# A change to a kernel

A Trainium2 kernel in raw Bass. Each change is traced through the code before it is run; then its result is given, and at the end why.

## The inputs

From the reference program:

~~~python
D_MODEL = 2048
BATCH = 1
SEQ = 256
DEPTH = 1
DEC_BATCH = 8
DEC_SEQ = 8
PAST_LEN = 2048
PAGE_SIZE = 128
D_MIX = 2 * D_MODEL
D_SSM = D_MIX // 2
D_CONV = D_MIX - D_SSM
SSD_HEAD_DIM = 64
SSD_HEADS = D_SSM // SSD_HEAD_DIM
SSD_GROUPS = 4
SSD_REP = SSD_HEADS // SSD_GROUPS
SSD_STATE = 128
SSD_CONV_W = 4
SSD_CHUNK = 128
D_XBC = D_SSM + 2 * SSD_GROUPS * SSD_STATE
CONF_CONV_W = 31
D_FF = 4 * D_MODEL
Z_END = D_SSM
XBC_END = Z_END + D_XBC
DT_END = XBC_END + SSD_HEADS
N_IN = DT_END + 2 * D_CONV
EPS = 1e-6
kernel_name = "hymba_ssd_conformer_sandwich_decoder_step"
_drawn_inputs = setup_inputs
def setup_inputs(seed: int = 0) -> dict:
    key = jax.random.key(seed)
    ks = jax.random.split(key, 24)
    nrm = lambda k, s, sc: jax.random.normal(k, s, jnp.float32) * sc
    dt0 = jnp.exp(jax.random.uniform(ks[8], (DEPTH, SSD_HEADS), jnp.float32) * (math.log(0.1) - math.log(0.001)) + math.log(0.001))
    dt_bias = dt0 + jnp.log(-jnp.expm1(-dt0))
    a_log = jnp.log(jax.random.uniform(ks[9], (DEPTH, SSD_HEADS), jnp.float32, 1.0, 16.0))
    return {
        "x_prompt": nrm(ks[0], (BATCH, SEQ, D_MODEL), 1.0),
        "x_sample": nrm(ks[1], (DEC_BATCH, DEC_SEQ, D_MODEL), 1.0),
        "state_ssm": nrm(ks[2], (DEPTH, DEC_BATCH, SSD_HEADS, SSD_HEAD_DIM, SSD_STATE), 0.3),
        "state_ssd_conv": nrm(ks[3], (DEPTH, DEC_BATCH, SSD_CONV_W - 1, D_XBC), 1.0),
        "state_conformer_conv": nrm(ks[4], (DEPTH, DEC_BATCH, CONF_CONV_W - 1, D_CONV), 0.5),
        "w_in": nrm(ks[5], (DEPTH, D_MODEL, N_IN), D_MODEL ** -0.5),
        "ssd_conv_w": nrm(ks[6], (DEPTH, SSD_CONV_W, D_XBC), SSD_CONV_W ** -0.5),
        "ssd_conv_b": nrm(ks[7], (DEPTH, D_XBC), 0.02),
        "dt_bias": dt_bias,
        "a_log": a_log,
        "d_skip": 1.0 + nrm(ks[10], (DEPTH, SSD_HEADS), 0.1),
        "ssd_norm_w": 1.0 + nrm(ks[11], (DEPTH, D_SSM), 0.05),
        "conf_conv_w": nrm(ks[12], (DEPTH, CONF_CONV_W, D_CONV), CONF_CONV_W ** -0.5),
        "conf_conv_b": nrm(ks[13], (DEPTH, D_CONV), 0.02),
        "conf_norm_w": 1.0 + nrm(ks[14], (DEPTH, D_CONV), 0.05),
        "conf_norm_b": nrm(ks[15], (DEPTH, D_CONV), 0.02),
        "w_out": nrm(ks[16], (DEPTH, D_MIX, D_MODEL), D_MIX ** -0.5),
        "norm_pre_mix": 1.0 + nrm(ks[17], (DEPTH, D_MODEL), 0.05),
        "norm_post_mix": 1.0 + nrm(ks[18], (DEPTH, D_MODEL), 0.05),
        "norm_pre_mlp": 1.0 + nrm(ks[19], (DEPTH, D_MODEL), 0.05),
        "norm_post_mlp": 1.0 + nrm(ks[20], (DEPTH, D_MODEL), 0.05),
        "w_up": nrm(ks[21], (DEPTH, D_MODEL, D_FF), D_MODEL ** -0.5),
        "w_down": nrm(ks[22], (DEPTH, D_FF, D_MODEL), D_FF ** -0.5),
    }
def setup_inputs(seed=0):
    import zlib
    import numpy as np
    out = dict(_drawn_inputs(seed))
    spreads = {}
    factors = {'conf_conv_b': 3.335, 'conf_norm_b': 6.93}
    for name, (base, spread) in spreads.items():
        noise = np.random.default_rng([zlib.crc32(name.encode()), seed]).standard_normal(out[name].shape)
        drawn = base * np.exp(spread * noise) if base else spread * noise
        out[name] = __import__('jax').numpy.asarray(drawn.astype(out[name].dtype))
    for name, factor in factors.items():
        out[name] = (out[name] * factor).astype(out[name].dtype)
    return out
~~~

## The kernel

This version passes the check below. Parts that the changes do not touch are left out, as marked.

~~~python
from contextlib import ExitStack
import numpy as np
import concourse.bass as bass
from concourse import mybir
F32 = mybir.dt.float32
F32R = mybir.dt.float32r
BF16 = mybir.dt.bfloat16
ALU = mybir.AluOpType
ACT = mybir.ActivationFunctionType
ds = bass.ds
P = 128
D = 2048
NT = D // P
SEQ = 256
NB, DS = 8, 8
TOK = SEQ + NB * DS
HEADS, HD, GROUPS, STATE = 32, 64, 4, 128
D_XBC = D + 2 * GROUPS * STATE
NX = D_XBC // P
TAPS, XTAPS = 31, 4
HALO, XHALO = TAPS - 1, XTAPS - 1
# ... lines 22 to 28 stand in the diff
XPEXT = XHALO + SEQ
XSEXT = XHALO + DS
XLEN = XPEXT + NB * XSEXT
# ... lines 32 to 42 left out
class Steps:
    def __init__(self, sem):
        self.sem, self.at, self.made = sem, 0, 0
    def inc(self, ins):
        ins.then_inc(self.sem, 1)
        self.at = self.at + 1
        self.made += 1
        return self.at
# ... lines 51 to 57 left out
def build(nc, x_prompt, x_sample, state_ssm, state_ssd_conv, state_conf, w_in, ssd_conv_w, ssd_conv_b,
# ... lines 59 to 61 left out
    with ExitStack() as ctx:
        def sem(name):
            return ctx.enter_context(nc.semaphore(name))
        slab = ctx.enter_context(nc.sbuf_tensor("slab", [P, 53200], F32, align_bytes=64))
        base = (int(nc.sbuf_base) - 53200 * 4)
        cursor = [0]
        def place(name, shape, dt=F32, at=None):
            size = int(np.prod(shape[1:])) * (2 if dt == BF16 else 4)
            size = -(-size // 32) * 8
            off = cursor[0] if at is None else at
            if at is None:
                cursor[0] += size
            assert off + size <= 53200, (name, off, size)
            return nc.alloc_sbuf_tensor_at(name, shape, dt, offset=base + 4 * off)
# ... lines 76 to 98 left out
        xd = place("xd", [P, 3, P], at=sc + 2048)
# ... lines 100 to 109 left out
        par = place("par", [P, NT, NROW])
        sw = place("sw", [P, NX, XTAPS + 1])
        ident = place("ident", [P, P])
# ... lines 113 to 121 stand in the diff
        blk = place("blk", [P, NB])
        eps = place("eps", [P, 2])
        sqp = place("sqp", [P, TOK], at=cursor[0])
        rb = place("rb", [P, TOK])
        dcol = place("dcol", [HEADS, 2])
        selt = place("selt", [P, 2, HD], BF16)
# ... lines 128 to 142 left out
        dsk = place("dsk", [1, HEADS], at=sm)
        hw = place("hw", [HEADS, 8, TOK], at=ar + 18432)
        hst = place("hst", [96, TOK], at=ar + 18432 + 8 * TOK)
        hb = place("hb", [HEADS, 3, TOK], BF16, at=ar + 18432 + 9 * TOK)
        wgt = place("wgt", [P, 2, TOK], at=sm)
# ... lines 148 to 159 left out
        ps = ctx.enter_context(nc.psum_tensor("ps", [P, 8, 512], F32))
# ... lines 161 to 166 left out
        dve_step, pool_step = sem("dve_step"), sem("pool_step")
# ... lines 168 to 178 left out
        dt_act, dt_dve, dt_trans, dt_ready = sem("dt_act"), sem("dt_dve"), sem("dt_trans"), sem("dt_ready")
# ... lines 180 to 190 left out
        xst_ready, xtile_trans, xd_ready, seg_done, exp_done, mixw_done = (
            sem("xst_ready"), sem("xtile_trans"), sem("xd_ready"), sem("seg_done"), sem("exp_done"),
            sem("mixw_done"))
# ... lines 194 to 200 stand in the diff
        hout_out, pst_out = sem("hout_out"), sem("pst_out")
        gss_done, gn_mm, gn_root, gn_done = sem("gss_done"), sem("gn_mm"), sem("gn_root"), sem("gn_done")
        xr_in, acc_done, rms_mm, rms_done, t4_done, x1_done = (
# ... lines 204 to 207 left out
        def rows(w, r0):
            return w[ds(r0, D), :].rearrange("(k p) n -> p k n", p=P)
# ... lines 210 to 212 left out
        def v_prompt(t, n, lo, hi):
            return vx[:, ds(t, n), lo:hi]
        def v_sample(t, n, lo, hi):
            return vx[:, ds(t, n), PEXT:VLEN].rearrange("p n (b j) -> p n b j", b=NB)[:, :, :, lo:hi]
        def v_sample1(t, lo, hi):
            return vx[:, t, PEXT:VLEN].rearrange("p (b j) -> p b j", b=NB)[:, :, lo:hi]
        def seqs(ap):
            return ap.rearrange("p (b j) -> p b j", b=NB)
# ... lines 221 to 228 left out
        def _(sp):
# ... lines 230 to 238 left out
            def body(mat, pair0, cols, i):
                for p in range(2):
                    for kq in range(4):
                        load(mat[:, 4 * kq:4 * kq + 4, ds(cols[p] , 256)], pair0 + 2 * i + p, kq)
# ... lines 243 to 252 left out
            with sp.Fori(0, 4) as q:
                with sp.Fori(0, 4) as i:
                    body(up_k, q_up(q), (D * q + 512 * i, D * q + 512 * i + 256), i)
                with sp.Fori(0, 4) as i:
                    for p in range(2):
                        for kq in range(4):
                            load(down_k[:, q, 4 * kq:4 * kq + 4, ds(512 * i + 256 * p, 256)],
                                 q_down(q) + 2 * i + p, kq)
        @block.gpsimd
        def _(pool):
            st = Steps(pool_step)
            pool.memset(ident[:], 0.0)
            pool.memset(identb[:], 0.0)
# ... lines 266 to 274 stand in the diff
            v = st.inc(pool.memset(blk[:], 1.0))
            pool.wait_ge(pool_step, v)
            for m in (ident, identb):
# ... lines 278 to 298 stand in the diff
            pool.affine_select(out=blk[:], in_=blk[:], compare_op=ALU.is_ge, fill=0.0, base=64 + DS - 1,
                               pattern=[[DS, NB]], channel_multiplier=-1).then_inc(consts, 1)
            for h in range(2):
# ... lines 302 to 314 left out
            def gather_v(i):
# ... lines 316 to 320 left out
                for n in range(2):
                    last = pool.tensor_copy(seqs(vst[:, n, HALO:VNEW]), v_sample1(2 * i + n, HALO, SEXT))
                last.then_inc(vst_ready, 1)
            def store_v(i):
                pool.wait_ge(vtok_ready, i + 1)
                pool.dma_start(p_cc[0, 0, :, ds(256 * i, 256)], vtok[0:HALO, :]).then_inc(vout, 16)
                pool.dma_start(s_cc[0, :, HALO - DS:HALO, ds(256 * i, 256)], vtok[HALO:VNEW, :]
                               ).then_inc(vout, 16)
            def sum_tile(j):
                pool.wait_ge(conv_turn, j + 2)
                pool.wait_ge(pool_step, st.at)
                plain()
                pool.tensor_tensor(msum[:, 0:SEQ], msum[:, 0:SEQ], vx[:, j, 0:SEQ], ALU.add)
                st.inc(pool.tensor_tensor(seqs(msum[:, SEQ:TOK]), seqs(msum[:, SEQ:TOK]),
# ... lines 335 to 356 left out
            def gather_x(i, p):
# ... lines 358 to 362 left out
                for n in range(2):
                    last = pool.tensor_copy(
                        seqs(xw[:, p, n, XHALO:XNEW]), seqs(xe[:, p, n, XPEXT:XLEN])[:, :, XSEXT - XHALO:XSEXT])
                last.then_inc(xw_ready, 1)
            def store_x(i):
                pool.wait_ge(xtok_ready, i + 1)
                pool.dma_start(p_sc[0, 0, :, ds(512 * i, 512)], xtok[0:XHALO, :]).then_inc(xout, 16)
                pool.dma_start(s_sc[0].rearrange("b j d -> (b j) d")[:, ds(512 * i, 512)], xtok[XHALO:XNEW, :]
# ... lines 371 to 403 left out
            pool.wait_ge(pool_step, st.at)
# ... lines 405 to 407 left out
            def square_tile(i, j):
# ... lines 409 to 411 left out
                if j == 0:
                    st.inc(pool.tensor_tensor(gss[:, i, :], g, g, ALU.mult))
                    return
                v = st.inc(pool.tensor_tensor(sqp[:], g, g, ALU.mult))
                pool.wait_ge(pool_step, v)
                plain()
                st.inc(pool.tensor_tensor(gss[:, i, :], gss[:, i, :], sqp[:], ALU.add))
                pool.wait_ge(pool_step, st.at)
                plain()
            pool.wait_ge(act_ready, 2 * NT)
            with pool.Fori(0, 4) as i:
                st.enter(i, 0, 7)
                for j in range(4):
                    pool.tensor_copy(selt[:], sel[:, ds(8 * i + 2 * j, 2)].unsqueeze(2).to_broadcast([P, 2, HD])
                                     ).then_inc(selt_ready, 1)
                    square_tile(i, j)
                st.leave(4)
            pool.wait_ge(pool_step, st.at)
            pool.sem_inc(gss_done, 1)
            pool.wait_ge(y_done, NT)
# ... lines 432 to 435 left out
            v = st.inc(pool.memset(acc2[:], 0.0))
            pool.wait_ge(pool_step, v)
            def square_pair(t0):
                plain()
                v = st.inc(pool.tensor_tensor(sq2[:], mix[:, ds(t0, 2), :], mix[:, ds(t0, 2), :], ALU.mult))
                pool.wait_ge(pool_step, v)
                plain()
                v = st.inc(pool.tensor_tensor(acc2[:], acc2[:], sq2[:], ALU.add))
                pool.wait_ge(pool_step, v)
# ... lines 445 to 452 left out
            v = st.inc(pool.memset(acc2[:], 0.0))
            pool.wait_ge(pool_step, v)
# ... lines 455 to 460 left out
            v = st.inc(pool.memset(acc2[:], 0.0))
            pool.wait_ge(pool_step, v)
            for r in range(8):
                pool.wait_ge(read_dve, 32 + r + 1)
                v = st.inc(pool.tensor_tensor(sq2[:], ya[:, 2 * r:2 * r + 2, :], ya[:, 2 * r:2 * r + 2, :],
                                              ALU.mult))
                pool.wait_ge(pool_step, v)
                v = st.inc(pool.tensor_tensor(acc2[:], acc2[:], sq2[:], ALU.add))
                pool.wait_ge(pool_step, v)
# ... lines 470 to 474 left out
        def _(act):
            def root(out, mean_square):
                act.activation(out, mean_square, ACT.Sqrt, bias=eps[:, 0:1]).then_inc(rooted, 1)
            def expect_root():
                act.activation(eps[0:1, 1:2], eps[0:1, 0:1], ACT.Sqrt)
            def split(pair, kq, width=256):
# ... lines 481 to 483 left out
                act.activation(whi[:, kq, :, 0:width], raw[:, kq, :, 0:width], ACT.Copy).then_inc(hi_done, 1)
# ... lines 485 to 505 left out
            act.activation(ss[:, 0:3], ss[:, 0:3], ACT.Sqrt, bias=eps[:, 0:1], scale=1.0 / D).then_inc(rooted, 1)
            act.wait_ge(par_trans, 1)
            act.activation(par[:, 0:8, :], ps[:, 5, 0:8 * NROW].rearrange("p (t r) -> p t r", t=8), ACT.Copy)
            act.activation(par[:, 8:16, :], ps[:, 6, 0:8 * NROW].rearrange("p (t r) -> p t r", t=8), ACT.Copy)
            act.activation(sw[:, NT:NX, :], ps[:, 6, 360:400].rearrange("p (t r) -> p t r", t=8), ACT.Copy
                           ).then_inc(par_copied, 1)
            act.wait_ge(par_copied, 1)
            act.activation(sw[:, 0:NT, :], par[:, :, R_XW:R_XB + 1], ACT.Copy).then_inc(par_done, 1)
            act.wait_ge(rb_mm, 1)
            act.activation(rb[:], ps[:, 4, 0:TOK], ACT.Copy).then_inc(rb_done, 1)
# ... lines 516 to 518 left out
            def keep_x(t):
                act.wait_ge(x_trans, t + 1)
                act.activation(xt0[:, t, :], ps[:, t % 4, 0:TOK], ACT.Copy).then_inc(x_copied, 1)
            keep_x(0)
            for t in range(NT):
# ... lines 524 to 526 left out
                act.activation(ahi[:, t, :], t1[:, t % 2, :], ACT.Copy, scale=par[:, t, R_PREMIX:R_PREMIX + 1]
# ... lines 528 to 534 left out
            def conv_states(batch):
                act.wait_ge(xt_stored, 16)
                for t in range(2 * batch, 2 * batch + 2):
                    act.wait_ge(cst_trans, t + 1)
                    act.activation(v_sample1(t, 0, HALO), ps[:, 6 + t % 2, 0:NB * HALO].rearrange(
                        "p (b j) -> p b j", b=NB), ACT.Copy).then_inc(cst_done, 1)
            def xconv_states(h):
                act.wait_ge(sst_trans, h + 1)
                act.activation(xs[:, 12 * h:12 * h + 12, :], ps[:, 5, 0:288].rearrange("p (t r) -> p t r", t=12),
                               ACT.Copy).then_inc(sst_done, 1)
            def dt_part(c):
                if c == 0:
                    act.wait_ge(weights_used, 4)
                    act.wait_ge(dcol_in, 32)
                    act.activation(hw[:, 0, :], ps[0:HEADS, 4, 0:TOK], ACT.Identity, bias=dcol[:, 0:1]
                                   ).then_inc(dt_act, 1)
                if c == 1:
                    act.wait_ge(dt_dve, 1)
                    act.activation(hw[:, 1, :], hw[:, 2, :], ACT.Exp, scale=-1.0)
                    act.activation(dcol[:, 1:2], dcol[:, 1:2], ACT.Exp).then_inc(dt_act, 1)
                if c == 3:
                    act.wait_ge(dt_dve, 2)
                    act.activation(hw[:, 6, :], hw[:, 5, :], ACT.Exp)
# ... lines 558 to 565 stand in the diff
                    act.wait_ge(read_dve, i)
                act.activation(sg[:], gemm_bank(0), ACT.Sigmoid).then_inc(read_act, 1)
            def v_rows(i):
# ... lines 569 to 571 left out
                act.activation(vtok[:], ps[0:VNEW, 5, 0:256], ACT.Copy).then_inc(vtok_ready, 1)
            def conv_begin(j):
# ... lines 574 to 576 left out
                act.activation(vacc()[:, 0:SEQ], vx[:, j, k:k + SEQ], ACT.Identity, scale=w, bias=b)
                act.activation(seqs(vacc()[:, SEQ:TOK]), v_sample1(j, k, k + DS), ACT.Identity, scale=w,
                               bias=b).then_inc(conv_begun, 1)
# ... lines 580 to 597 left out
            def xbc_evac(i, p):
# ... lines 599 to 604 left out
                act.activation(buf[:, :, :, 0:XHALO],
                               xs[:, ds(4 * i + 2 * p, 2), :].rearrange("p n (b j) -> p n b j", b=NB), ACT.Copy)
                act.activation(xe[:, p, :, XHALO:XPEXT], ps[:, 2 * p:2 * p + 2, 0:SEQ], ACT.Copy)
                act.activation(buf[:, :, :, XHALO:XSEXT],
                               ps[:, 2 * p:2 * p + 2, SEQ:TOK].rearrange("p n (b j) -> p n b j", b=NB),
                               ACT.Copy).then_inc(read_act, 1)
                act.wait_ge(read_act, 8 + 2 * i + p + 1)
                for n in range(2):
                    t = 4 * i + 2 * p + n
                    last = act.activation(xacc(n)[:, 0:XLEN - XHALO], xe[:, p, n, XHALO:XLEN], ACT.Identity,
                                          scale=sw[:, t, XTAPS - 1:XTAPS], bias=sw[:, t, XTAPS:XTAPS + 1])
                last.then_inc(xacc_begun, 1)
            def xbc_silu(i, p):
                act.wait_ge(xconv_done, 2 * i + p + 1)
                for n in range(2):
                    t = 4 * i + 2 * p + n
                    act.activation(xb[:, t, 0:SEQ], xacc(n)[:, 0:SEQ], ACT.Silu)
                    last = act.activation(seqs(xb[:, t, SEQ:TOK]), seqs(xacc(n)[:, XPEXT:XLEN])[:, :, 0:DS],
                                          ACT.Silu)
                last.then_inc(xb_done, 1)
            def x_rows(i):
# ... lines 626 to 628 left out
                act.activation(xtok[:], ps[0:XNEW, 5, :], ACT.Copy).then_inc(xtok_ready, 1)
# ... lines 630 to 651 left out
            def z_silu(i, p):
                act.wait_ge(weights_used, 4 * (Q_Z + 2 * i + p) + 4)
                act.activation(zg[:, ds(4 * i + 2 * p, 2), :], gemm_bank(p), ACT.Silu).then_inc(read_act, 1)
# ... lines 655 to 667 left out
            def square_group(gg):
# ... lines 669 to 672 left out
                for n in range(4):
                    last = act.activation(seqs(sqb[:, n, SEQ:TOK]), v_sample1(4 * gg + n, 0, DS), ACT.Square)
# ... lines 675 to 678 left out
            for c in range(8):
                ahead(Q_Z, 3, c)
                if c == 0:
                    act.wait_ge(mean_mm, 1)
                    act.activation(rb[:], ps[:, 4, 0:TOK], ACT.Copy).then_inc(mean_done, 1)
# ... lines 684 to 690 left out
            def conf_silu(t):
                w, b = par[:, t, R_NW:R_NW + 1], par[:, t, R_NB:R_NB + 1]
                act.wait_ge(cn_done, t // 4 + 1)
                act.activation(vx[:, t, 0:SEQ], vx[:, t, 0:SEQ], ACT.Silu, bias=b, scale=w)
                act.activation(v_sample1(t, 0, DS), v_sample1(t, 0, DS), ACT.Silu, bias=b, scale=w
# ... lines 696 to 700 left out
            def stage_x(T):
                if not (isinstance(T, int) and T == 0):
                    act.wait_ge(xtile_trans, T)
                act.activation(xst[:], xb[:, T, :], ACT.Copy).then_inc(xst_ready, 1)
            def stage_b(i):
                if not (isinstance(i, int) and i == 0):
                    act.wait_ge(cb_done, i)
                act.activation(bt[:], xb[:, NT + i, :], ACT.Copy).then_inc(bt_ready, 1)
# ... lines 709 to 711 left out
            def store_h(T):
                act.wait_ge(hnew_done, T + 1)
                act.dma_start(s_ssm[0].rearrange("b (t e) p n -> (e p) t b n", e=2)[:, T], hout[:]
                              ).then_inc(hout_out, 16)
# ... lines 716 to 721 stand in the diff
                    first = isinstance(i, int) and i == 0 and j == 0
                    ahead(Q_WC, i, 2 * j)
                    if j == 0:
# ... lines 725 to 734 stand in the diff
                                   ).then_inc(h0t_ready, 1)
                    if not first:
                        act.wait_ge(hnew_done, T)
                    if not (final and j == 3):
                        load_h0(T + 1, (j + 1) % 2)
                    ahead(Q_WC, i, 2 * j + 1)
                    act.wait_ge(ecb_mm, T + 1)
# ... lines 742 to 749 stand in the diff
                        p = j // 2
                        act.wait_ge(weights_used, 4 * (Q_WC + 2 * i + p) + 4)
                        act.activation(mix[:, ds(4 * i + 2 * p, 2), :], gemm_bank(0), ACT.Copy
# ... lines 753 to 758 left out
            act.wait_ge(dt_ready, 1)
# ... lines 760 to 773 left out
            act.activation(gss[:], ps[:, 2:6, 0:TOK], ACT.Sqrt, bias=eps[:, 0:1], scale=float(GROUPS)
                           ).then_inc(rooted, 1)
            for t in range(NT):
                act.wait_ge(gn_done, t // 4 + 1)
                act.wait_ge(weights_used, 4 * Q_WS)
                act.activation(ahi[:, t, :], zg[:, t, :], ACT.Copy, scale=par[:, t, R_SSD:R_SSD + 1]
# ... lines 780 to 786 left out
            for t in range(NT):
                act.wait_ge(x1_done, t + 1)
                act.activation(ahi[:, t, :], mix[:, t, :], ACT.Copy, scale=par[:, t, R_PREMLP:R_PREMLP + 1]
# ... lines 790 to 792 left out
            def up(q, i, start=False):
                for c in range(8):
# ... lines 795 to 798 left out
                    if c % 4 == 3:
# ... lines 800 to 804 left out
                        act.activation(hhi[:, ds(4 * i + 2 * p, 2), :], hs[:], ACT.Copy).then_inc(hhi_done, 1)
            def down(q, i, last=False):
                for c in range(8):
                    if not (last and c >= 6):
                        ahead(q_down(q), i, c)
                    if c % 4 == 3 and isinstance(q, int) and q == 0:
                        p = c // 4
                        act.wait_ge(weights_used, 4 * (q_down(q) + 2 * i + p) + 4)
                        act.activation(ya[:, ds(4 * i + 2 * p, 2), :], gemm_bank(p), ACT.Copy
# ... lines 814 to 832 left out
            for g in range(4):
                act.wait_ge(ot_trans, g + 1)
                b = 3 * (g % 2)
                act.activation(yo[:, 0:2, 512 * g:512 * g + 512], ps[:, b:b + 2, :], ACT.Copy)
                act.activation(yo[0:NB * DS, 2, 512 * g:512 * g + 512], ps[0:NB * DS, b + 2, :], ACT.Copy
# ... lines 838 to 849 left out
        def _(dve):
# ... lines 851 to 861 left out
            dve.tensor_copy(prow[R_DSKIP:R_DSKIP + 1, :].rearrange("a (h p) -> a h p", p=HD),
                            dsk[:].unsqueeze(2).to_broadcast([1, HEADS, HD])).then_inc(dsk_done, 1)
            dve.wait_ge(rooted, 1)
            dve.wait_ge(consts, 3)
            dve.wait_ge(dve_step, st.inc(dve.reciprocal(ss[:, 0:3], ss[:, 0:3])))
            for c in range(3):
                last = dve.tensor_scalar(diag[:, c, :], ident[:], ss[:, c:c + 1], None, ALU.mult)
# ... lines 869 to 871 left out
            def in_lo(t):
                dve.wait_ge(ahi_done, t + 1)
                dve.scalar_tensor_tensor(out=alo[:, t, :], in0=t1[:, t % 2, :],
                                         scalar=par[:, t, R_PREMIX:R_PREMIX + 1],
                                         in1=ahi[:, t, :].bitcast(F32), op0=ALU.mult, op1=ALU.subtract
# ... lines 877 to 879 left out
            for t in range(NT):
# ... lines 881 to 883 left out
                dve.tensor_tensor(t1[:, t % 2, :], ps[:, t % 4, 0:TOK], rb[:], ALU.mult).then_inc(t1_done, 1)
# ... lines 885 to 891 left out
            def chain(ins):
                dve.wait_ge(dve_step, st.inc(ins))
# ... lines 894 to 896 left out
            def dt_part(c):
# ... lines 898 to 918 left out
                if c == 3:
# ... lines 920 to 931 left out
                    dve.tensor_tensor(seqs(hw[:, DL, SEQ:TOK]),
                                      seqs(hw[:, E, SEQ:TOK])[:, :, DS - 1:DS].to_broadcast([HEADS, NB, DS]),
                                      seqs(hw[:, E, SEQ:TOK]), ALU.subtract).then_inc(dt_dve, 1)
# ... lines 935 to 964 left out
            def conv(j, c):
# ... lines 966 to 970 left out
                for k in range(CUTS[c] - 1, CUTS[c + 1] - 1, -1):
                    src = (vx[:, j, k:k + SEQ], v_sample1(j, k, k + DS))
                    for s in range(2):
                        if k < TAPS - 2:
                            dve.wait_ge(dve_step, part_at[s])
                        ins = dve.scalar_tensor_tensor(
                            out=acc[s] if k else src[s], in0=src[s], scalar=par[:, j, R_CONV + k:R_CONV + k + 1],
                            in1=acc[s], op0=ALU.mult, op1=ALU.add)
                        if k == 0 and s == 1:
                            ins.then_inc(conv_turn, 1)
                        else:
                            part_at[s] = st.inc(ins)
# ... lines 983 to 1000 left out
            def xconv(i, p):
                dve.wait_ge(xacc_begun, 2 * i + p + 1)
                last_at = [0] * 2
                for k in range(XTAPS - 2, -1, -1):
                    for n in range(2):
# ... lines 1006 to 1009 left out
                        ins = dve.scalar_tensor_tensor(out=acc, in0=xe[:, p, n, k:k + XLEN - XHALO],
                                                       scalar=sw[:, t, k:k + 1], in1=acc, op0=ALU.mult,
# ... lines 1012 to 1014 left out
                        else:
                            last_at[n] = st.inc(ins)
# ... lines 1017 to 1039 left out
            def on_group(gg, op, sem_):
                v = v_prompt(4 * gg, 4, 0, SEQ)
                dve.tensor_tensor(v, v, rb[:, 0:SEQ].unsqueeze(1).to_broadcast([P, 4, SEQ]), op)
                v = v_sample(4 * gg, 4, 0, DS)
                dve.tensor_tensor(v, v, seqs(rb[:, SEQ:TOK]).unsqueeze(1).to_broadcast([P, 4, NB, DS]), op
# ... lines 1045 to 1063 left out
            for gg in range(4):
                on_group(gg, ALU.mult, cn_done)
# ... lines 1066 to 1081 left out
            def wc(i):
                for j in range(4):
# ... lines 1084 to 1086 left out
                    if j == 0:
# ... lines 1088 to 1090 left out
                        dve.tensor_tensor(bm[:], btok[:, 2, :].unsqueeze(1).to_broadcast([P, NB, P]),
                                          blk[:].unsqueeze(2).to_broadcast([P, NB, P]), ALU.mult
                                          ).then_inc(bm_ready, 1)
                    dve.wait_ge(xtile_trans, T + 1)
                    if not first:
                        dve.wait_ge(y_done, T)
                    dve.tensor_tensor(xd[:].rearrange("p c (h d) -> p c h d", h=2), xt3,
                                      tcol[:, :, ds(HEADS + 2 * T, 2)].unsqueeze(3).to_broadcast([P, 3, 2, HD]),
                                      ALU.mult)
# ... lines 1100 to 1112 stand in the diff
                        dve.wait_ge(hout_out, 16 * T)
                        dve.wait_ge(pst_out, 16 * T)
                    for b in range(NB):
                        col = P + DS * b + DS - 1
                        last = dve.scalar_tensor_tensor(
                            out=hout[:, b, :], in0=h0[:, j % 2, b, :], scalar=ecb[:, col:col + 1],
                            in1=ps[:, 6 + b // 4, (b % 4) * P:(b % 4 + 1) * P], op0=ALU.mult, op1=ALU.add)
                    last.then_inc(hnew_done, 1)
                    v = st.inc(dve.tensor_scalar(s0s[:], ps[:, 4, 0:P], ecb[:, P - 1:P], None, ALU.mult))
                    dve.wait_ge(dve_step, v)
                    dve.tensor_tensor(pst[:], ps[:, 4, P:2 * P], s0s[:], ALU.add).then_inc(pst_done, 1)
                    dve.wait_ge(y_done, T + 1)
                    v1 = st.inc(dve.tensor_tensor(yoff[:], ps[:, 5, TOK:512], ecb[:], ALU.mult))
                    v2 = st.inc(dve.scalar_tensor_tensor(
                        out=ysum[:], in0=xb[:, T, :], scalar=par[:, T, R_DSKIP:R_DSKIP + 1],
                        in1=ps[:, 5, 0:TOK], op0=ALU.mult, op1=ALU.add))
# ... lines 1129 to 1131 left out
                    dve.tensor_tensor(zg[:, T, :], ysum[:], zg[:, T, :], ALU.mult).then_inc(g_done, 1)
# ... lines 1133 to 1135 left out
            dve.wait_ge(dt_ready, 1)
# ... lines 1137 to 1143 left out
            for g in range(GROUPS):
                dve.reciprocal(gss[:, g, :], gss[:, g, :]).then_inc(gn_root, 1)
                dve.wait_ge(gn_root, g + 1)
                dve.tensor_tensor(zg[:, 4 * g:4 * g + 4, :], zg[:, 4 * g:4 * g + 4, :],
                                  gss[:, g, :].unsqueeze(1).to_broadcast([P, 4, TOK]), ALU.mult
                                  ).then_inc(gn_done, 1)
            for t in range(NT):
                dve.wait_ge(ahi_done, 2 * NT + t + 1)
                dve.scalar_tensor_tensor(out=alo[:, t, :], in0=zg[:, t, :], scalar=par[:, t, R_SSD:R_SSD + 1],
                                         in1=ahi[:, t, :].bitcast(F32), op0=ALU.mult, op1=ALU.subtract
                                         ).then_inc(act_ready, 1)
            with dve.Fori(0, 4) as i:
                for c in range(8):
                    ahead(Q_WS, i, c)
                    if c % 4 == 3:
                        p = c // 4
                        dve.wait_ge(weights_used, 4 * (Q_WS + 2 * i + p) + 4)
                        m = mix[:, ds(4 * i + 2 * p, 2), :]
# ... lines 1162 to 1169 left out
            for g in range(4):
                if g:
                    dve.wait_ge(x1_done, 4 * g)
                dve.tensor_tensor(t4[:], mix[:, 4 * g:4 * g + 4, :], rb[:].unsqueeze(1).to_broadcast([P, 4, TOK]),
                                  ALU.mult).then_inc(t4_done, 1)
                dve.wait_ge(t4_done, g + 1)
                for n in range(4):
                    t = 4 * g + n
                    dve.scalar_tensor_tensor(out=mix[:, t, :], in0=t4[:, n, :],
                                             scalar=par[:, t, R_POSTMIX:R_POSTMIX + 1], in1=xr[:, t, :],
                                             op0=ALU.mult, op1=ALU.add).then_inc(x1_done, 1)
                for n in range(4):
                    t = 4 * g + n
                    dve.wait_ge(ahi_done, 3 * NT + t + 1)
                    dve.scalar_tensor_tensor(out=alo[:, t, :], in0=mix[:, t, :],
                                             scalar=par[:, t, R_PREMLP:R_PREMLP + 1],
                                             in1=ahi[:, t, :].bitcast(F32), op0=ALU.mult, op1=ALU.subtract
                                             ).then_inc(act_ready, 1)
            dve.wait_ge(pst_out, 16 * NT)
            rbb = rb2[:].unsqueeze(1).to_broadcast([P, 2, TOK])
            def up(q, i, start=False):
                for c in range(8):
# ... lines 1192 to 1197 left out
                    if c % 4 == 3:
# ... lines 1199 to 1201 left out
                        dve.scalar_tensor_tensor(out=rh[:], in0=gemm_bank(p), scalar=0.0, in1=rbb,
                                                 op0=ALU.max, op1=ALU.mult).then_inc(rh_done, 1)
                        dve.wait_ge(hhi_done, n + 1)
                        dve.tensor_tensor(hlo[:, ds(4 * i + 2 * p, 2), :], hs[:],
                                          hhi[:, ds(4 * i + 2 * p, 2), :].bitcast(F32), ALU.subtract
                                          ).then_inc(hid_ready, 1)
            def down(q, i, last=False):
                for c in range(8):
                    if not (last and c >= 6):
                        ahead(q_down(q), i, c)
                    if c % 4 == 3 and not (isinstance(q, int) and q == 0):
                        p = c // 4
                        dve.wait_ge(weights_used, 4 * (q_down(q) + 2 * i + p) + 4)
                        m = ya[:, ds(4 * i + 2 * p, 2), :]
# ... lines 1216 to 1238 left out
            for g in range(4):
                dve.wait_ge(x1_done, NT + 4 * g)
                dve.tensor_tensor(t4[:], ya[:, 4 * g:4 * g + 4, :], rb[:].unsqueeze(1).to_broadcast([P, 4, TOK]),
                                  ALU.mult).then_inc(t4_done, 1)
                dve.wait_ge(t4_done, 4 + g + 1)
                for n in range(4):
                    t = 4 * g + n
                    dve.scalar_tensor_tensor(out=mix[:, t, :], in0=t4[:, n, :],
                                             scalar=par[:, t, R_POSTMLP:R_POSTMLP + 1], in1=mix[:, t, :],
                                             op0=ALU.mult, op1=ALU.add).then_inc(x1_done, 1)
        @block.tensor
        def _(pe):
# ... lines 1251 to 1311 left out
            def turn_dt():
                pe.wait_ge(dt_dve, 3)
                for c, off in enumerate((0, P, TOK - P)):
                    last = pe.transpose(ps[:, 4, c * 96:(c + 1) * 96], hst[:, off:off + P], ident[0:96, 0:96])
# ... lines 1316 to 1373 left out
            def z(i, tail=False):
                for p in range(2):
                    pe.wait_ge(read_act, 20 + 2 * i + p - 1)
                    for kq in range(4):
# ... lines 1378 to 1380 left out
                        if tail and p == 0 and kq == 0:
                            pe.wait_ge(msum_done, 1)
                            pe.wait_ge(dt_ready, 1)
# ... lines 1384 to 1395 left out
            def scan_front(i, j):
                T = 4 * i + j
                first = isinstance(i, int) and i == 0 and j == 0
                if j == 0:
                    pe.wait_ge(bt_ready, i + 1)
                    if not first:
                        pe.wait_ge(pst_done, T)
                        pe.wait_ge(hts_ready, T)
                        pe.wait_ge(mixw_done, 2 * T)
# ... lines 1405 to 1407 left out
                    for c, off in enumerate((0, P, TOK - P)):
                        last = pe.transpose(ps[:, 4, c * P:(c + 1) * P], bt[:, off:off + P], ident[:])
                    last.then_inc(bt_trans, 1)
                    for c, off in enumerate((0, P, TOK - P)):
                        hi = min((c + 1) * P, TOK)
                        last = pe.matmul(ps[:, 2, c * P:hi], bt[:, off:off + P], xb[:, NT + GROUPS + i, c * P:hi],
# ... lines 1414 to 1419 left out
                for c, off in enumerate((0, P, TOK - P)):
                    last = pe.transpose(ps[:, 4, c * P:(c + 1) * P], xst[:, off:off + P], ident[:])
# ... lines 1422 to 1427 left out
                    last = pe.transpose(ps[:, 6 + b // 4, (b % 4) * P:(b % 4 + 1) * P], h0[:, j % 2, b, :],
                                        ident[:])
                last.then_inc(h0_trans, 1)
# ... lines 1431 to 1449 stand in the diff
                first = isinstance(i, int) and i == 0 and j == 0
                segment(T, 1, first)
                if not first:
                    pe.wait_ge(ecb_ready, T)
                pe.wait_ge(selt_ready, T + 1)
                pe.wait_ge(mixw_done, 2 * T + 1)
                pe.matmul(ps[:, 2, TOK:512], selt[:].rearrange("p h d -> p (h d)"),
                          ecum3[:, P:TOK], start=True, stop=True).then_inc(ecb_mm, 1)
                pe.wait_ge(xd_ready, T + 1)
                pe.wait_ge(btok_ready, i + 1)
                pe.matmul(ps[:, 4, 384:512], btok[:, 0, :], xdd[:, 0, :], start=True, stop=True
# ... lines 1461 to 1467 stand in the diff
                              xb[:, NT + GROUPS + i, SEQ + DS * b:SEQ + DS * (b + 1)], start=True, stop=True)
                pe.wait_ge(hts_ready, T + 1)
                pe.matmul(ps[:, 5, TOK:448], hts[:], xb[:, NT + GROUPS + i, P:SEQ], start=True, stop=True)
                for c in range(2):
                    pe.matmul(ps[:, 4, c * P:(c + 1) * P], xdd[:, c, :], btok[:, c, :], start=True, stop=True)
                pe.wait_ge(bm_ready, i + 1)
                for h in range(2):
# ... lines 1475 to 1481 stand in the diff
                    p, kq = j // 2, 2 * (j % 2)
                    if first and j < 2:
                        pe.wait_ge(act_ready, NT + 4 * kq + 4)
# ... lines 1485 to 1498 left out
            pe.wait_ge(mixw_done, 2 * NT)
# ... lines 1500 to 1502 left out
            def gemm(pair0, i, hi, lo, counts, operand=None):
                for p in range(2):
                    for s, v in counts(p):
                        pe.wait_ge(s, v)
                    for kq in range(4):
                        if operand and p == 0:
                            pe.wait_ge(operand[0], operand[1] + operand[2] * (kq + 1))
                        granule(pair0 + 2 * i + p, kq, 2 * p, hi, lo)
# ... lines 1511 to 1552 left out
            for g in range(4):
# ... lines 1554 to 1557 left out
                for n in range(4):
                    t, cols = 4 * g + n, slice(n * P, (n + 1) * P)
                    pe.transpose(ps[:, b, cols], mix[:, t, 0:P], ident[:])
                    pe.transpose(ps[:, b + 1, cols], mix[:, t, P:SEQ], ident[:])
                    last = pe.transpose(ps[0:64, b + 2, cols], mix[:, t, SEQ:TOK], ident[:])
# ... lines 1563 to 1567 left out
_OUTS = [(1, SEQ, D), (NB, DS, D), (1, 1, HEADS, HD, STATE), (1, 1, XHALO, D_XBC), (1, 1, HALO, D),
         (1, NB, HEADS, HD, STATE), (1, NB, XHALO, D_XBC), (1, NB, HALO, D)]
def kernel(**inputs):
# ... lines 1571 to 1578 left out
    for i, shape in enumerate(_OUTS):
# ... lines 1580 to 1584 left out
~~~

## The check

Each version is built for the chip and then run in the instruction-level simulator with its race detector on. The run must end, and the outputs must be finite and agree with the reference within bounds. A version can fail by a data race, a semaphore race, a deadlock, NaN or inf, wrong values, a read of memory that it has not written, or a refusal by the build. The simulator fills memory that was never written with NaN and refuses most reads of bytes that still belong to an earlier tile. The race detector takes semaphore waits and drains, with what follows from them, as order. Queue order serves between TensorE's matmuls and transposes, except in the row-tile case below; on another engine it does not order a compute instruction's write after an earlier compute instruction's read, whatever the distance. It also counts as data races, when nothing orders them, two engines on one PSUM bank and 32-partition quadrant, reads included; two matmuls from different row tiles of one tiling mode into one bank and quadrant; and two Pool instructions in which different Q7 cores both read or both write the same 16 partitions, the cores being counted from each operand's start partition. A wait on an engine's compute instruction covers its earlier compute instructions. Most reads of SBUF or PSUM bytes last written under another tensor's name are refused, padding included.

## Change 1, to the kernel above

~~~diff
--- before.py
+++ after.py
@@ -22,7 +22,6 @@
 D_FF = 4 * D
 COL_Z, COL_XBC, COL_DT, COL_GLU = 0, D, D + D_XBC, D + D_XBC + HEADS
 EPS = 1e-6
-MASKED = -1.0e30
 PEXT = HALO + SEQ
 SEXT = HALO + DS
 VLEN = PEXT + NB * SEXT
@@ -113,9 +112,9 @@
         identb = place("identb", [P, P], BF16)
         ones = place("ones", [P, P])
         mean1 = place("mean1", [P, P])
-        mneg = place("mneg", [P, TOK], BF16)
+        mtri = place("mtri", [P, TOK])
         sel = place("sel", [P, HEADS], BF16)
-        nsel = place("nsel", [P, HEADS], BF16)
+        ncol = place("ncol", [P, 3, HEADS])
         cum3 = place("cum3", [P, TOK], BF16)
         ecum3 = place("ecum3", [P, TOK], BF16)
         tcol = place("tcol", [P, 3, 96])
@@ -194,7 +193,7 @@
         h0_in = [sem("h0_in0"), sem("h0_in1")]
         h0_trans, h0t_ready, pstart_done, hts_ready = (
             sem("h0_trans"), sem("h0t_ready"), sem("pstart_done"), sem("hts_ready"))
-        selt_ready = sem("selt_ready")
+        selt_ready, cb_masked = sem("selt_ready"), sem("cb_masked")
         ecb_mm, ecb_ready, st_done, hnew_done, pst_done, y_done, y_read, g_done = (
             sem("ecb_mm"), sem("ecb_ready"), sem("st_done"), sem("hnew_done"), sem("pst_done"),
             sem("y_done"), sem("y_read"), sem("g_done"))
@@ -266,9 +265,8 @@
             pool.memset(ones[:], 1.0)
             pool.memset(eps[:], EPS)
             pool.memset(mean1[:], 1.0 / D)
-            pool.memset(mneg[:], 0.0)
+            pool.memset(mtri[:], 1.0)
             pool.memset(sel[:], 0.0)
-            pool.memset(nsel[:], 0.0)
             pool.memset(ss[:], 1.0)
             pool.memset(cum3[:], 0.0)
             pool.memset(ecum3[:], 0.0)
@@ -278,21 +276,20 @@
                 pool.affine_select(out=m[:], in_=m[:], compare_op=ALU.not_equal, fill=1.0, base=0,
                                    pattern=[[-1, P]], channel_multiplier=1).then_inc(consts, 1)
             for c in range(2):
-                half = mneg[:, c * P:(c + 1) * P]
-                pool.affine_select(out=half, in_=half, compare_op=ALU.is_ge, fill=MASKED, base=0,
+                half = mtri[:, c * P:(c + 1) * P]
+                pool.affine_select(out=half, in_=half, compare_op=ALU.is_ge, fill=0.0, base=0,
                                    pattern=[[1, P]], channel_multiplier=-1)
-            third = seqs(mneg[:, SEQ:TOK])
-            v = st.inc(pool.affine_select(out=third, in_=third, compare_op=ALU.is_ge, fill=MASKED, base=64,
+            third = seqs(mtri[:, SEQ:TOK])
+            v = st.inc(pool.affine_select(out=third, in_=third, compare_op=ALU.is_ge, fill=0.0, base=64,
                                           pattern=[[DS, NB], [1, DS]], channel_multiplier=-1))
             pool.wait_ge(pool_step, v)
-            pool.affine_select(out=third, in_=third, compare_op=ALU.is_ge, fill=MASKED, base=-64,
+            pool.affine_select(out=third, in_=third, compare_op=ALU.is_ge, fill=0.0, base=-64,
                                pattern=[[-DS, NB], [0, DS]], channel_multiplier=1)
-            for m, one in ((sel, 1.0), (nsel, -1.0)):
-                for part in range(3):
-                    v = st.inc(pool.affine_select(out=m[:], in_=m[:], compare_op=ALU.not_equal, fill=one,
-                                                  base=-HEADS * part, pattern=[[-1, HEADS]],
-                                                  channel_multiplier=1))
-                    pool.wait_ge(pool_step, v)
+            for part in range(3):
+                v = st.inc(pool.affine_select(out=sel[:], in_=sel[:], compare_op=ALU.not_equal, fill=1.0,
+                                              base=-HEADS * part, pattern=[[-1, HEADS]],
+                                              channel_multiplier=1))
+                pool.wait_ge(pool_step, v)
             v = st.inc(pool.affine_select(out=blk[:], in_=blk[:], compare_op=ALU.is_ge, fill=0.0, base=-64,
                                           pattern=[[-DS, NB]], channel_multiplier=1))
             pool.wait_ge(pool_step, v)
@@ -558,8 +555,9 @@
                     act.activation(hw[:, 7, :], hw[:, 4, :], ACT.Exp).then_inc(dt_act, 1)
                 if c == 7:
                     act.wait_ge(dt_trans, 1)
-                    act.activation(tcol[:], ps[:, 4, 0:288].rearrange("p (c r) -> p c r", c=3), ACT.Copy
-                                   ).then_inc(dt_ready, 1)
+                    cols = ps[:, 4, 0:288].rearrange("p (c r) -> p c r", c=3)
+                    act.activation(tcol[:], cols, ACT.Copy)
+                    act.activation(ncol[:], cols[:, :, 0:HEADS], ACT.Copy, scale=-1.0).then_inc(dt_ready, 1)
             def sigmoid(i):
                 act.wait_ge(weights_used, 4 * (Q_GLU + 2 * i) + 4)
                 if not (isinstance(i, int) and i == 0):
@@ -716,6 +714,13 @@
                 act.wait_ge(pst_done, T + 1)
                 act.dma_start(p_ssm[0, 0].rearrange("(t e) p n -> (e p) t n", e=2)[:, T], pst[:]
                               ).then_inc(pst_out, 16)
+            def decay(T, e):
+                act.wait_ge(seg_done, 2 * T + e + 1)
+                for c in range(3):
+                    lo, hi = c * P, min((c + 1) * P, TOK)
+                    last = act.activation(wgt[:, e, lo:hi], ps[:, 3, lo:hi], ACT.Exp,
+                                          bias=ncol[:, c, ds(2 * T + e, 1)])
+                last.then_inc(exp_done, 1)
             def wc(i, final=False):
                 for j in range(4):
                     T = 4 * i + j
@@ -725,10 +730,9 @@
                         act.wait_ge(bt_trans, i + 1)
                         act.activation(btok[:], ps[:, 4, 0:384].rearrange("p (c n) -> p c n", c=3), ACT.Copy
                                        ).then_inc(btok_ready, 1)
-                    act.wait_ge(seg_done, 2 * T + 1)
                     if not first:
                         act.wait_ge(y_done, T)
-                    act.activation(wgt[:, 0, :], ps[:, 3, 0:TOK], ACT.Exp).then_inc(exp_done, 1)
+                    decay(T, 0)
                     act.wait_ge(h0_trans, T + 1)
                     act.activation(h0t[:, 0:4, :], ps[:, 6, :].rearrange("p (b n) -> p b n", b=4), ACT.Copy)
                     act.activation(h0t[:, 4:8, :], ps[:, 7, :].rearrange("p (b n) -> p b n", b=4), ACT.Copy
@@ -742,8 +746,7 @@
                     if not first:
                         act.wait_ge(y_read, T)
                     act.activation(ecb[:], ps[:, 2, TOK:512], ACT.Copy).then_inc(ecb_ready, 1)
-                    act.wait_ge(seg_done, 2 * T + 2)
-                    act.activation(wgt[:, 1, :], ps[:, 3, 0:TOK], ACT.Exp).then_inc(exp_done, 1)
+                    decay(T, 1)
                     act.wait_ge(pstart_done, T + 1)
                     act.activation(hts[:], ps[:, 4, 384:512], ACT.Copy).then_inc(hts_ready, 1)
                     if j % 2:
@@ -1100,13 +1103,18 @@
                     dve.tensor_tensor(xdd[:].rearrange("p c (h d) -> p c h d", h=2), xt3,
                                       tcol[:, :, ds(2 * HEADS + 2 * T, 2)].unsqueeze(3).to_broadcast([P, 3, 2, HD]),
                                       ALU.mult).then_inc(xd_ready, 1)
+                    cb = ps[:, 2, 0:TOK]
                     if j == 0:
                         dve.wait_ge(cb_done, i + 1)
+                        dve.tensor_tensor(cb, cb, mtri[:], ALU.mult).then_inc(cb_masked, 1)
+                        dve.wait_ge(cb_masked, i + 1)
                     dve.wait_ge(exp_done, 2 * T + 1)
-                    dve.tensor_tensor(wgt[:, 0, :], ps[:, 2, 0:TOK], wgt[:, 0, :], ALU.mult).then_inc(mixw_done, 1)
+                    dve.scalar_tensor_tensor(out=wgt[:, 0, :], in0=wgt[:, 0, :], scalar=1.0, in1=cb,
+                                             op0=ALU.min, op1=ALU.mult).then_inc(mixw_done, 1)
                     ahead(Q_WC, i, 2 * j + 1)
                     dve.wait_ge(exp_done, 2 * T + 2)
-                    dve.tensor_tensor(wgt[:, 1, :], ps[:, 2, 0:TOK], wgt[:, 1, :], ALU.mult).then_inc(mixw_done, 1)
+                    dve.scalar_tensor_tensor(out=wgt[:, 1, :], in0=wgt[:, 1, :], scalar=1.0, in1=cb,
+                                             op0=ALU.min, op1=ALU.mult).then_inc(mixw_done, 1)
                     dve.wait_ge(st_done, T + 1)
                     dve.wait_ge(ecb_ready, T + 1)
                     if not first:
@@ -1431,19 +1439,14 @@
             def segment(T, e, first):
                 if not (first and e == 0):
                     pe.wait_ge(exp_done, 2 * T + e)
-                seg = ps[:, 3, 0:TOK]
-                pe.matmul(seg, identb[:], mneg[:], start=True, stop=False)
-                pe.matmul(seg, sel[:, ds(2 * T + e, 1)].to_broadcast([P, P]), cum3[:], start=False, stop=False)
-                for c, off in enumerate((0, P, TOK - P)):
-                    lo, hi = c * P, min((c + 1) * P, TOK)
-                    last = pe.matmul(ps[:, 3, lo:hi], cum3[:, off:off + P],
-                                     nsel[:, ds(2 * T + e, 1)].to_broadcast([P, hi - lo]), start=False, stop=(c == 2))
-                last.then_inc(seg_done, 1)
-            def within(T, e):
+                pe.matmul(ps[:, 3, 0:TOK], sel[:, ds(2 * T + e, 1)].to_broadcast([P, P]), cum3[:],
+                          start=True, stop=True).then_inc(seg_done, 1)
+            def within():
                 for c in range(3):
                     lo, hi = c * P, min((c + 1) * P, TOK)
-                    last = pe.matmul(ps[e * HD:(e + 1) * HD, 5, lo:hi], xd[:, c, e * HD:(e + 1) * HD],
-                                     wgt[:, e, lo:hi], start=True, stop=True)
+                    for e in range(2):
+                        last = pe.matmul(ps[e * HD:(e + 1) * HD, 5, lo:hi], xd[:, c, e * HD:(e + 1) * HD],
+                                         wgt[:, e, lo:hi], start=True, stop=True)
                 return last
             def scan_back(i, j):
                 T = 4 * i + j
@@ -1461,7 +1464,6 @@
                           ).then_inc(pstart_done, 1)
                 if not first:
                     pe.wait_ge(y_read, T)
-                within(T, 0)
                 pe.wait_ge(h0t_ready, T + 1)
                 for b in range(NB):
                     pe.matmul(ps[:, 5, 448 + DS * b:456 + DS * b], h0t[:, b, :],
@@ -1475,7 +1477,7 @@
                     last = pe.matmul(ps[:, 6 + h, :], xdd[:, 2, :], bm[:, 4 * h:4 * h + 4, :], start=True, stop=True)
                 last.then_inc(st_done, 1)
                 pe.wait_ge(mixw_done, 2 * T + 2)
-                within(T, 1).then_inc(y_done, 1)
+                within().then_inc(y_done, 1)
             def wc(i):
                 first = isinstance(i, int) and i == 0
                 for j in range(4):
~~~

### Trace

1. Inventory of the diff, in order.
- `MASKED` is removed.
- `mneg` (bf16 [P,320]) becomes `mtri` (F32 [P,320]). `nsel` (bf16 [P,32]) becomes `ncol` (F32 [P,3,32]).
- Semaphore `cb_masked` is added.
- Pool setup: `mtri` starts at 1.0 and is filled with 0.0. `sel` alone gets the diagonal selects.
- ACT `dt_part(7)`: `tcol` and then `ncol` are copied from bank 4. `dt_ready` moves to the second copy.
- ACT `decay(T, e)`: three Exp pieces from bank 3 with bias `ncol`. It replaces one Exp.
- DVE `wc`: bank 2 is multiplied in place by `mtri` at j == 0, and both mixes use min(.,1)*cb.
- PE `segment`: one matmul into bank 3. `within` for half 0 moves after `mixw_done, 2*T+2`, where half 1 already stood.

2. Space. `mneg` took 160 words and `mtri` takes 320. `nsel` took 16 and `ncol` takes 96. Growth is 240 words, or 960 bytes, against the 53200-word slab. Many `place` lines are left out, so the total cannot be formed. The `at=` buffers are relative or absolute, and the printed ones anchor to `sm`, `ar`, `sc` or the cursor. Growth is small and a small risk remains.

3. Mask contents. Halves: `pattern=[[1, P]]`, `channel_multiplier=-1` keeps l - s >= 0. Third, rows being tokens 192..319: the first select keeps p <= 64 + 8b + j, and the second keeps p >= 64 + 8b. For b=0, j=0 only p=64 survives. For b=7, j=7, p=120..127 survive. This is causal inside each sample sequence, and the carried rows 0..63 become zero. It is the same set that the additive mask kept.

4. Is `mtri` complete before DVE reads it? Its memset precedes the `blk` memset, whose step is waited. The two overlapping third selects have `pool.wait_ge(pool_step, v)` between them. All of these precede the final `blk` select, which carries the third `consts` increment. DVE has `dve.wait_ge(consts, 3)` near its start, and a wait on an engine's compute instruction covers its earlier compute instructions. Ordered. The three `sel` selects each retain their own wait.

5. Bank 4 to `ncol`. Columns 0:32 of each 96-wide block are negated, giving [P,3,32]. `dt_ready` comes after both copies, so PE's `pe.wait_ge(dt_ready, 1)` before it reuses the bank covers both reads. Same-engine visibility: ACT runs `act.wait_ge(dt_ready, 1)` after the `wc` definition and before the calls, so the bias reads are fenced. `xd` takes `HEADS + 2*T` and `xdd` takes `2*HEADS + 2*T`, leaving the first 32 columns. Whether these hold the cumulative sum is decided in left-out `hst` writes. Nothing printed contradicts it.

6. Arithmetic. `sel` has ones at h, 32+h and 64+h, so `sel.T @ cum3` gives the sum of the three bf16 parts at token l on every partition. `start=True, stop=True` overwrites [0:320] of bank 3. Exp with bias -cum[s] gives exp(cum[l] - cum[s]). The old matmuls gave the same difference plus the mask. Piece c=2 uses lo=256, hi=320 and column block 2, transposed from offset 192, which matches `cb`'s rows.

7. Can the unmasked difference overflow? For l < s it is positive. With A up to 16 and dt around 0.1, some heads sum past 88 over 127 steps, so Exp may give inf in `wgt`. `scalar_tensor_tensor` takes min(inf, 1.0) = 1 and multiplies by `cb`, already 0 there. No inf*0 arises. Causal entries have differences at or below zero apart from rounding, so min leaves them alone. The stated check asks for finite outputs, and these are. Whether an intermediate inf by itself is rejected is the uncertainty that stays open.

8. Bank 2, T=0: PE writes `cb`, then `cb_done`=1. DVE waits for 1, multiplies in place, increments `cb_masked` to 1 and waits for it, then mixes at `exp_done` 1. PE's next access to bank 2 is `ecb_mm`, behind `mixw_done, 2*T + 1` = 1, so the mask write cannot meet it. ACT reads [320:512] after `ecb_mm` 1 and before `decay(0,1)`. DVE's second read waits for `exp_done` 2, after that ACT read. No two engines meet in the bank.

9. Middle trip T=5 (j=1): no new mask. Columns 0:320 still hold the masked `cb`, since `ecb_mm` writes only TOK:512 and `start` clears written-bits, not data, as the Trainium skill's PSUM page states. At T=8 (i=2, j=0), PE waits for `mixw_done, 16` and `hts_ready, 8` before rewriting `cb`. DVE then waits for `cb_done` 3 and `cb_masked` 3. At T=12 the mask count is 4. Each increment has one producer.

10. Operand legality: the mask multiply has one PSUM input, one SBUF input and F32 PSUM output. The mix has `wgt` in SBUF and `cb` in PSUM. One PSUM tensor input each stays within the VectorE rule. The ACT bias is F32 [P,1] in SBUF with a dynamic column.

11. Bank 3 and `wgt`. `segment(T,0)` waits for `exp_done` 2T, `segment(T,1)` for 2T+1. The increment sits on the last of ACT's three reads, so PE cannot overwrite early. `decay(T,0)` writes `wgt[:,0]` after `y_done, T`. That follows PE's last reads and, through `mixw_done` 2T, DVE's. `decay(T,1)` inherits that wait. First trip: `seg_done` 1, `exp_done` 1. Last, T=15: `seg_done` 32, `exp_done` 32, `mixw_done` 32. PE's tail wait `mixw_done, 2 * NT` matches.

12. Moving `within(T, 0)`: its only adjacent wait, `y_read, T`, remains and now guards the h0t matmuls. Between them stand `h0t_ready`, `hts_ready`, `bm_ready` and `mixw_done, 2*T + 2`, none of which needs the moved matmuls. `xd_ready` is already waited. `y_done` is on c=2, e=1, the last of the six. Outputs at partitions 0:64 and 64:128 are different column tiles with the same 128-row contraction, so no row-tile conflict exists. Columns 0:320 are disjoint from 320:448 and 448:512, and every matmul is a single start/stop, so bit clearing harms nothing.

13. Cycle search: ACT `decay(T,0)` needs `seg_done` 2T+1 and `y_done` T, both issued by PE before it needs `exp_done` 2T+1. PE's `ecb_mm` needs `mixw_done` 2T+1, which needs `cb_done` and `exp_done` 2T+1, both earlier. No cycle appears.

14. Weighing: no fault follows from the printed lines. The riskiest new access is DVE's in-place write to bank 2, closed by `pe.wait_ge(mixw_done, 2 * T + 1)`. The main residual danger is the overflowing Exp, neutralised by `ALU.min` but possibly reported on the way. Slab space and the meaning of the first 32 columns are lesser unknowns. The forecast is a pass.

Verdict before the run: it passes the check (chance of passing: 66 in 100).

### Result

The version produced NaN or inf.

~~~text
NonfiniteError: dt.float32@ps_set+1536:[[4096, 128], [1, 128]]_acted has 139 nonfinite elements, 0.848388671875%
~~~

## Trying a fix

Step 7 found it. `ps_set+1536` is bank 3, column 0, so the first Exp piece in `decay`; its 139 nonfinite results are the positive differences. `ALU.min` comes too late: the argument needs clamping before Exp, cheapest on ACT in `decay`, for both halves.

~~~diff
--- before.py
+++ after.py
@@ -115,5 +115,4 @@
         mtri = place("mtri", [P, TOK])
         sel = place("sel", [P, HEADS], BF16)
-        ncol = place("ncol", [P, 3, HEADS])
         cum3 = place("cum3", [P, TOK], BF16)
         ecum3 = place("ecum3", [P, TOK], BF16)
@@ -194,5 +193,5 @@
         h0_trans, h0t_ready, pstart_done, hts_ready = (
             sem("h0_trans"), sem("h0t_ready"), sem("pstart_done"), sem("hts_ready"))
-        selt_ready, cb_masked = sem("selt_ready"), sem("cb_masked")
+        selt_ready, cb_masked, gap_done = sem("selt_ready"), sem("cb_masked"), sem("gap_done")
         ecb_mm, ecb_ready, st_done, hnew_done, pst_done, y_done, y_read, g_done = (
             sem("ecb_mm"), sem("ecb_ready"), sem("st_done"), sem("hnew_done"), sem("pst_done"),
@@ -556,7 +555,6 @@
                 if c == 7:
                     act.wait_ge(dt_trans, 1)
-                    cols = ps[:, 4, 0:288].rearrange("p (c r) -> p c r", c=3)
-                    act.activation(tcol[:], cols, ACT.Copy)
-                    act.activation(ncol[:], cols[:, :, 0:HEADS], ACT.Copy, scale=-1.0).then_inc(dt_ready, 1)
+                    act.activation(tcol[:], ps[:, 4, 0:288].rearrange("p (c r) -> p c r", c=3), ACT.Copy
+                                   ).then_inc(dt_ready, 1)
             def sigmoid(i):
                 act.wait_ge(weights_used, 4 * (Q_GLU + 2 * i) + 4)
@@ -719,7 +717,9 @@
                 for c in range(3):
                     lo, hi = c * P, min((c + 1) * P, TOK)
-                    last = act.activation(wgt[:, e, lo:hi], ps[:, 3, lo:hi], ACT.Exp,
-                                          bias=ncol[:, c, ds(2 * T + e, 1)])
-                last.then_inc(exp_done, 1)
+                    last = act.activation(wgt[:, e, lo:hi], ps[:, 3, lo:hi], ACT.Relu,
+                                          bias=tcol[:, c, ds(2 * T + e, 1)], scale=-1.0)
+                last.then_inc(gap_done, 1)
+                act.wait_ge(gap_done, 2 * T + e + 1)
+                act.activation(wgt[:, e, :], wgt[:, e, :], ACT.Exp, scale=-1.0).then_inc(exp_done, 1)
             def wc(i, final=False):
                 for j in range(4):
~~~

Relu of cum[s] - cum[l] is never negative, so Exp with `scale=-1.0` stays within 0 and 1, and causal entries keep their value. `gap_done` orders the in-place Exp after all three Relu writes and ends at 32. `exp_done` still follows every bank 3 read. `ncol` has no reader left and frees 96 words. Remaining risks are one more semaphore, the first 32 columns of `tcol` being the cumulative sum, and a fault that the stop hid. Chance of passing: 84 in 100.

The patched version passed the check.

The run confirms that clamping before Exp cures the overflow and that `gap_done` counts correctly; it was not run on a chip. The `hst` writes that would put the cumulative sum in the first 32 columns of `tcol` are left out, so on that point the patch rests on the pass. The 139 are not "the positive differences" as such: only differences above about 88.7 overflow. "Cheapest" was not timed. The patch gives up `ncol` and adds an ACT wait and one more instruction per half. `ALU.min` is now needless, and both mixes could become plain multiplies.

## Why change 1 failed

The deciding rule is the check's own: it lists NaN or inf as a failure, and the message shows that this covers Exp's own result. Before the change the matmul of `mneg` put `MASKED`, -1e30, on these entries before Exp, which gave 0. By the code's arithmetic a chip would likely be unharmed, since `min` with 1.0 gives 1 and `cb` is 0 there; this was not run.

The trace in hindsight. Step 7 reached the cause and dropped it. It wrote that "Exp may give inf in `wgt`", then reasoned "The stated check asks for finite outputs, and these are", and left an intermediate inf "open". The check also lists "NaN or inf" among the ways a version fails, without limiting it to outputs.

The size could also have been worked out. `a_log` is drawn up to log 16 and `dt0` up to 0.1, so, with dt taken at its bias alone, a head near both limits has a decay of the order of 16 × 0.1 × 127 ≈ 203 across one chunk, far above 88.7. With 32 heads drawn, some overflow was to be expected.

Step 14 rightly named the overflowing Exp as the main residual danger, "possibly reported on the way", but its "no fault follows from the printed lines" and its forecast of a pass were false. Steps 3, 8 and 11, on the mask rows and the counts for banks 2 and 3, hold on recount.

To carry over. When a mask moves from before an Exp to after it, bound the exponent of the entries that were masked, using the input ranges. A clamp or a zero applied after the Exp does not stop the inf that this check reports on the Exp's own result.
